# A change to a kernel

A Trainium2 kernel in raw Bass. Each change is traced through the code before it is run; then its result is given, and at the end why.

## The inputs

From the reference program:

~~~python
D_MODEL = 1024
BATCH = 1
SEQ = 256
DEPTH = 2
F32 = jnp.float32
EPS = 1e-6
MEM_LEN = 256
MAX_POS_OFFSET = 1024
SSM_WIDTH = 512
SSM_GROUP = 16
SSM_GROUPS = SSM_WIDTH // SSM_GROUP
SSM_STATE = 64
DT_MIN = 1e-3
DT_MAX = 1e-1
ATT_HEAD_DIM = 64
ATT_SLOTS = 4
DIL_PAIRS = ((128, 1), (512, 4), (2048, 16))
N_DIL = len(DIL_PAIRS)
ATT_HEADS = ATT_SLOTS * N_DIL
ATT_WIDTH = ATT_HEADS * ATT_HEAD_DIM
ATT_OUT = ATT_SLOTS * ATT_HEAD_DIM
BLOCK = 128
ROPE_THETA = 10000.0
X_HEADS = 4
X_HEAD_DIM = 128
X_WIDTH = X_HEADS * X_HEAD_DIM
N_BRANCH = 3
IN_COLS = SSM_WIDTH + 3 * ATT_WIDTH + X_WIDTH + N_BRANCH * D_MODEL
D_FF = 2816
N_EXPERTS = 8
TOP_K = 2
D_FF_EXPERT = 3584
N_DENSE = (DEPTH + 1) // 2
N_MOE = DEPTH // 2
kernel_name = 'hybrid_s5_dilated_memory_moe_block'
~~~

The reference program's inputs, by name, type and shape:

~~~text
x: float32 [1, 256, 1024]
mem: float32 [1, 256, 1024]
positions: int32 [1, 256]
norm_mix: float32 [2, 1024]
w_in: float32 [2, 1024, 6400]
ssm_a_re: float32 [2, 32, 64]
ssm_a_im: float32 [2, 32, 64]
ssm_log_dt: float32 [2, 32]
ssm_b_re: float32 [2, 32, 64, 16]
ssm_b_im: float32 [2, 32, 64, 16]
ssm_c_re: float32 [2, 32, 16, 64]
ssm_c_im: float32 [2, 32, 16, 64]
ssm_d: float32 [2, 512]
ssm_w_glu: float32 [2, 512, 1024]
w_ssm_out: float32 [2, 512, 1024]
att_q_norm: float32 [2, 64]
att_k_norm: float32 [2, 64]
w_att_out: float32 [2, 256, 1024]
norm_mem: float32 [2, 1024]
w_mem_kv: float32 [2, 1024, 1024]
mem_q_norm: float32 [2, 128]
mem_k_norm: float32 [2, 128]
w_mem_out: float32 [2, 512, 1024]
w_o: float32 [2, 1024, 1024]
norm_ffn: float32 [2, 1024]
ffn_w_gate: float32 [1, 1024, 2816]
ffn_w_up: float32 [1, 1024, 2816]
ffn_w_down: float32 [1, 2816, 1024]
moe_w_router: float32 [1, 1024, 8]
moe_w_gate: float32 [1, 8, 1024, 3584]
moe_w_up: float32 [1, 8, 1024, 3584]
moe_w_down: float32 [1, 8, 3584, 1024]
~~~

## The kernel

This version passes the check below. Parts that the changes do not touch are left out, as marked.

~~~python
import math
from contextlib import ExitStack
import numpy as np
import concourse.bass as bass
from concourse import mybir
F32 = mybir.dt.float32
F32R = mybir.dt.float32r
I32 = mybir.dt.int32
ALU = mybir.AluOpType
ACT = mybir.ActivationFunctionType
AX = mybir.AxisListType
P = 128
BANK = 512
# ... lines 14 to 21 left out
def decoder_trunk(nc, x_in, mem_in, positions, norm_mix, w_in, a_re, a_im, log_dt, b_re, b_im,
# ... lines 23 to 25 left out
    _, SEQ, D = x_in.shape
    MEM = mem_in.shape[1]
    L = norm_mix.shape[0]
    C = SEQ // P
    KD = D // P
    COLS = w_in.shape[2]
    GROUPS, STATE = a_re.shape[1:]
# ... lines 33 to 38 left out
    HD = g_q.shape[1]
    SLOTS = w_att_out.shape[1] // HD
    DIL = (1, 4, 16)
    SPAN = 128
    NG = len(DIL)
    HEADS = NG * SLOTS
    AW = HEADS * HD
# ... lines 46 to 50 left out
    NE = router.shape[2]
# ... lines 52 to 54 left out
    KT = TILE // BANK
# ... lines 56 to 60 left out
    NF = FF // 256
    FFN_TILES = 3 * NF
# ... lines 63 to 75 stand in the diff
    ctx = ExitStack()
    sems = {}
    def sem(name):
        if name not in sems:
            sems[name] = ctx.enter_context(nc.semaphore(name))
        return sems[name]
    def buffers(stack):
        return lambda name, shape, dt=F32: stack.enter_context(nc.sbuf_tensor(name, shape, dt))
    with ctx:
        sb = buffers(ctx)
        ps = ctx.enter_context(nc.psum_tensor("ps", [P, 8, BANK], F32))
        def renamed(name, shape, dt):
            with ExitStack() as place:
                return place.enter_context(nc.sbuf_tensor(name, shape, dt))
        sb("edge", [P, 224])
        x = sb("x", [P, C, D])
        end_halves = renamed("end_halves", [P, 2, BANK], F32R)
        end_hi, end_lo = end_halves[:, 0], end_halves[:, 1]
        h_hi = renamed("h_hi", [P, C, D], F32R)
# ... lines 95 to 110 stand in the diff
        before = sb("before", [P, P])
        ramp_i = sb("ramp_i", [P, SEQ], I32)
        ramp = sb("ramp", [P, SEQ])
# ... lines 114 to 116 left out
        gains = par[:, 0:3 * L * KD].rearrange("p (i l k) -> p i l k", i=3, l=L)
# ... lines 118 to 120 left out
        rs = sb("rs", [P, 4])
        half_neg = sb("half_neg", [P, 64])
        half_pi = sb("half_pi", [P, 1])
        mark = sb("mark", [P, 1])
# ... lines 125 to 132 stand in the diff
        mask = sb("mask", [P, NG * 3 * P])
# ... lines 134 to 143 left out
        soT_lo = renamed("soT_lo", [P, KS, SEQ], F32R)
        gT = mb("gT", [P, KS, SEQ])
# ... lines 146 to 152 stand in the diff
        cT = mb("cT", [P, NJ, 2, 2 * GCH])
        pos_i = mb("pos_i", [P, C], I32)
# ... lines 155 to 202 left out
        fb = buffers(ffn)
# ... lines 204 to 211 left out
        hT_hi = buffers(dense_only)("hT_hi", [P, KD, SEQ], F32R)
        hT_lo = buffers(dense_only)("hT_lo", [P, KD, SEQ], F32R)
        dense_only.close()
# ... lines 215 to 228 stand in the diff
        xe_lo = fb("xe_lo", [P, KD, P], F32R)
        y_rows = renamed("y_rows", [P, D], F32)
        y_hi = fb("y_hi", [P, D], F32R)
        y_part = renamed("y_part", [P, D], F32)
        y_lo = fb("y_lo", [P, D], F32R)
        disp_plain = renamed("disp_plain", [P, C, 2, P], F32)
        disp = fb("disp", [P, C, 2, P], F32R)
# ... lines 236 to 242 left out
        slot_of = fb("slot_of", [P, C, NE + 1])
# ... lines 244 to 251 left out
        slot_at = fb("slot_at", [P, C, NE])
        gate_at = fb("gate_at", [P, C, NE])
# ... lines 254 to 261 stand in the diff
            return pair if isinstance(pair, int) and pair < NE // 2 else pair - (NE // 2 - 1)
        def combines_before(e):
            return e - (NE - 1)
        def hidden_place(n):
# ... lines 266 to 275 stand in the diff
            return (3, 1)[n] if odd and group == 2 else (group + 2 * n) % 4
        SHORT_ROUNDS = tuple(tuple((odd, half, g) for half in range(2) for g in range(2)) for odd in range(2))
        DOWN_ROUNDS = (((0, 0, 0), (0, 0, 1), (0, 0, 2), (0, 1, 1)),
                       ((0, 1, 2), (1, 0, 1), (0, 1, 0), (1, 0, 2)),
                       ((1, 0, 0), (1, 1, 2), (1, 1, 0), (1, 1, 1)))
        def taken_blocks(part):
            return range(part * KT, (part + 1) * KT)
        def groups(e):
            return 2 if e in SHORT else 3
        def slots(e):
            return GROUP * groups(e)
        def last_rows_of(half):
# ... lines 288 to 295 stand in the diff
            return t.rearrange("p (b i j) -> p i b j", i=4, j=2 * GROUP)
# ... lines 297 to 301 left out
        def spread(a, axis, n):
            a = a.unsqueeze(axis)
            shape = list(a.shape)
            shape[axis] = n
            return a.to_broadcast(shape)
# ... lines 307 to 377 left out
        USES, MIDDLE = tile_uses()
# ... lines 379 to 385 left out
        def mixer_use(l, i):
            name, count = USES[i]
# ... lines 388 to 418 left out
        lparams = sem("layer_params_loaded")
# ... lines 420 to 426 stand in the diff
        EARLIER = [len(range(r, MIXED, R)) for r in range(R)] + [sum(n % R == r for n in PAIRS) for r in range(R)] + [0]
        EARLIER = [count + 1 for count in EARLIER]
# ... lines 429 to 445 left out
        def _(sp):
            def load(n, src, shift=0, blocks_=None, cols_=slice(None)):
                if n >= R:
# ... lines 449 to 451 left out
                    else:
                        name, count = USES[i]
# ... lines 454 to 471 left out
            for l in range(L):
# ... lines 473 to 475 left out
                if l == 0:
                    n0 = MIX_TILES
                    def load_pair(n, f, half, shift=0):
                        rows = slice(half * KT * P, (half + 1) * KT * P)
# ... lines 480 to 482 left out
                        sp.dma_start(v[:, :, 256:BANK], up).then_inc(up_full[n % R], 16)
# ... lines 484 to 495 left out
            sp.dma_start(rt[:], router[0].rearrange("(k p) e -> p k e", p=P)).then_inc(sem("router_loaded"), 16)
            sp.wait_ge(sem("slot_used"), L * (UNITS + 2))
            sp.wait_ge(sem("probsT_ready"), L * UNITS)
            experts_at = list(range(FIXED))
            def load_order():
                sp.wait_ge(sem("routed"), 1)
# ... lines 502 to 511 stand in the diff
                    sp.wait_ge(sem("mixer_hi_ready"), 2 * L * MIX_TILES)
                elif n == KD + RD - 2:
                    sp.wait_ge(sem("columns_done"), COL_TILES * L)
# ... lines 515 to 521 left out
                sp.dma_start(place, src).then_inc(arrived[0], 16)
            def load_down(n):
                if n >= RD:
                    sp.wait_ge(sem("down_tiles_used"), n - RD + 1)
                else:
                    sp.wait_ge(sem("hidden_tiles_used"), KD + (n - 2) % RD + 1)
# ... lines 528 to 533 left out
                sp.dma_start(ring_d[:, n % RD, :].rearrange("p (k n) -> p k n", n=D), src).then_inc(full_d[n % RD], 16)
# ... lines 535 to 590 left out
        def _(pool):
            built = sem("pool_chain")
            n = [0]
            def chain(ins):
                n[0] += 1
                ins.then_inc(built, 1)
                pool.wait_ge(built, n[0])
# ... lines 598 to 670 left out
            for c in range(C):
                for g in range(NG):
                    last = nc.gpsimd.affine_select(out=gmask(c, g), in_=gmask(c, g), compare_op=ALU.is_ge, fill=NEG,
                                                   base=c * P, pattern=[[-1, (c + 1) * P]], channel_multiplier=1)
# ... lines 675 to 686 left out
            for l in range(L):
# ... lines 688 to 722 left out
                rsqrt_mean(rs[:, 2:2 + C], ss[:, 2:2 + C], D, (sem("x_squared"), 2 * l + 2), sem("x_rs"))
                if l == 0:
                    load_matrices(nc.gpsimd, 1)
                    ssm_zeros(1)
                    second_input(1)
# ... lines 728 to 778 stand in the diff
            tr = [0]
# ... lines 780 to 806 left out
            def part(n, i, tiles, lhs, k_tile, width=BANK, between=None):
# ... lines 808 to 868 left out
                        pe.wait_ge(sem("memT_scaled"), 1)
# ... lines 870 to 1190 left out
            def experts():
# ... lines 1192 to 1215 left out
                nc.tensor.matmul(ps[:, 3, 2 * NE:3 * NE], ones_r[:], sel[:, 1, :], start=False,
# ... lines 1217 to 1224 stand in the diff
                            for c in range(C):
                                last = nc.tensor.matmul(o, part_[:, c, k * P:(k + 1) * P],
                                                        disp[:, c].rearrange("p i s -> p (i s)"),
                                                        start=i == 0 and c == 0, stop=i == 1 and c == C - 1,
                                                        skip_group_check=True)
                    last.then_inc(sem("gathered"), 1)
# ... lines 1231 to 1264 left out
                    last.then_inc(sem("split_used"), 1)
# ... lines 1266 to 1293 stand in the diff
                    e, own = h // 2, h // 2 % 2 * P
                    for k in range(KD):
                        n = hidden_tiles[0]
# ... lines 1297 to 1304 stand in the diff
                        for g in range(groups(e)):
                            for i in range(4):
                                last = nc.tensor.matmul(ps[GROUP * i:GROUP * (i + 1), banks + g, 0:BLOCK].rearrange(
# ... lines 1308 to 1310 left out
                                                        skip_group_check=True)
                        last.then_inc(sem("hidden_tiles_used"), 1)
                def gate_columns(h):
                    if h == 1:
                        pe.wait_ge(sem("gates_ready"), 1)
                    elif h > 1:
                        pe.wait_ge(sem("products_ready"), h)
# ... lines 1318 to 1322 left out
                def down_columns(h, part):
                    e = h // 2
                    pe.wait_ge(sem("aT_ready"), h + 1)
                    if h % 2 == 0 and part == 0 and e > 0:
                        pe.wait_ge(sem("y_taken"), e)
                    for i in ((0, 1, 2), (3, 4, 5, 6))[part]:
# ... lines 1329 to 1331 left out
                        pe.wait_ge(full_d[n % RD], 16 * (EARLIER[n % RD] + n // RD + 1))
                        w = ring_d[:, n % RD, :].rearrange("p (k n) -> p k n", n=D)
                        for round_ in down_rounds(e):
                            for q, (odd, half, g) in enumerate(round_):
                                only = g == 2
                                last = nc.tensor.matmul(ps[GROUP * q:GROUP * (q + 1), 4 + half, :],
# ... lines 1338 to 1340 left out
                                                        stop=end and (only or odd == 1), skip_group_check=True)
# ... lines 1342 to 1348 stand in the diff
                            last = nc.tensor.transpose(ps[:, 2, col:col + P], disp_plain[:, c, half, :], ident[:])
# ... lines 1350 to 1362 left out
                def first_pass():
# ... lines 1364 to 1374 stand in the diff
                            taken_transposes(*rows_at(h))
# ... lines 1376 to 1379 left out
                def expert(pair, odd, last_one):
# ... lines 1381 to 1391 left out
                    def step(f, shift, first, between=None, gathers=None):
# ... lines 1393 to 1395 left out
                        if gathers == 1:
                            pe.wait_ge(sem("xe_scaled"), 2 * gathers_before(pair + 1) + 1)
# ... lines 1398 to 1422 left out
                def first_gather():
# ... lines 1424 to 1440 stand in the diff
                    gate_first(2 * pair0 - NE)
# ... lines 1442 to 1458 left out
        def _(act):
# ... lines 1460 to 1889 left out
            def experts():
# ... lines 1891 to 1910 left out
                for c in range(C):
                    nc.scalar.activation(h_hi[:, c, :], x[:, c, :], ACT.Copy, scale=rs[:, 2 + c:3 + c]).then_inc(
                        sem("h_hi_ready"), 1)
# ... lines 1914 to 1917 left out
                def gathered_high(pair, odd, half):
                    k = slice(half * KT, (half + 1) * KT)
                    act.wait_ge(sem("xe_scaled"), 2 * gathers_before(pair) + 1 + half)
                    nc.scalar.activation(xe_hi[:, k], xe[:, k, odd * P:(odd + 1) * P], ACT.Copy).then_inc(
# ... lines 1922 to 1958 stand in the diff
                def expert(pair, odd, last_one):
# ... lines 1960 to 1968 left out
                    def act_hi(a, down_done, dst=aT_hi):
                        act.wait_ge(sem("actT_done"), a)
                        act.wait_ge(sem("split_used"), down_done)
                        nc.scalar.activation(dst[:, 0:BANK], ps[:, 2, :], ACT.Copy).then_inc(sem("aT_hi_ready"), 1)
# ... lines 1973 to 2003 left out
                def one_pass(pair0):
                    base = 2 * pair0 - NE
# ... lines 2006 to 2023 left out
        def _(dve):
# ... lines 2025 to 2027 left out
            def chain(ins):
                n[0] += 1
                ins.then_inc(done, 1)
                dve.wait_ge(done, n[0])
# ... lines 2032 to 2482 left out
                last.then_inc(sem("memT_scaled"), 1)
# ... lines 2484 to 2575 left out
            def gates_by_place():
# ... lines 2577 to 2579 left out
                for c in range(C):
                    chain(V.tensor_tensor(same, at_place[:], spread(gate[:, c, others], 1, SORTED), ALU.mult))
                    chain(V.tensor_reduce(gate_at[:, c, others], same, AX.X, ALU.add))
# ... lines 2583 to 2591 stand in the diff
                chain(V.tensor_reduce(rstat[:, 2:4], gate[:], AX.X, ALU.add))
# ... lines 2593 to 2605 stand in the diff
                    last.then_inc(sem("dispatch_ready"), 1)
                def scale_gathered(pair, half, bank=6):
                    k = slice(half * KT, (half + 1) * KT)
                    dve.wait_ge(sem("gathered"), 2 * gathers_before(pair) + 1 + half)
                    V.tensor_tensor(xe[:, k], ps[:, bank:bank + 2, :].rearrange("p b (k t) -> p (b k) t", t=2 * P),
                                    spread(gains[:, 2, 1, k], 2, 2 * P), ALU.mult).then_inc(sem("xe_scaled"), 1)
                def gathered_low(e, odd, half):
                    k = slice(half * KT, (half + 1) * KT)
                    dve.wait_ge(sem("xe_hi_ready"), 2 * e + 1 + half)
                    V.tensor_tensor(xe_lo[:, k], xe[:, k, odd * P:(odd + 1) * P], xe_hi[:, k].bitcast(F32),
                                    ALU.subtract).then_inc(sem("xe_ready"), 1)
# ... lines 2617 to 2627 left out
                def product(h):
                    dve.wait_ge(sem("hidden_tiles_used"), 2 * KD * (h + 1))
# ... lines 2630 to 2632 left out
                    for g in range(n):
                        up, gate_ = (t.rearrange("p (b j k) -> p b k j", j=GROUP, k=2)
                                     for t in (ps[:, bank + g, 0:BLOCK], gates[:, g]))
                        last = V.tensor_tensor(acts[:, g].rearrange("p (b k j) -> p b k j", k=2, j=GROUP), up, gate_,
# ... lines 2637 to 2652 stand in the diff
                        even, odd = (slice(GROUP * q, GROUP * (q + 1)) for q in (
# ... lines 2654 to 2659 left out
                        else:
                            for g in range(2):
                                q = down_quarter(1, g, 0)
# ... lines 2663 to 2682 stand in the diff
                            last = V.tensor_scalar(disp_plain[:, c, half, last_rows_of(half)], slot_ramp[:, 0:2 * GROUP],
                                                   slot_at[:, c, NE - 1:NE], None, ALU.is_equal)
                    last.then_inc(sem("dispatch_ready"), 1)
                def last_rows():
                    y = ps[:, 4:6, :].rearrange("p b n -> p (b n)")
                    for half, (high, low) in enumerate((("y_half_hi_ready", "y_half_ready"), ("y_hi_ready", "y_ready"))):
                        o = slice(half * BANK, (half + 1) * BANK)
# ... lines 2690 to 2720 stand in the diff
                    ci = combines_before(2 * pair + odd)
# ... lines 2722 to 2733 left out
                    if ahead_:
                        dve.wait_ge(sem("gathered"), 2 * gathers_before(pair) + 2)
# ... lines 2736 to 2768 left out
                def one_pass(pair0):
                    base = 2 * pair0 - NE
# ... lines 2771 to 2823 left out
~~~

## The check

Each version is built for the chip and then run in the instruction-level simulator with its race detector on. The run must end, and the outputs must be finite and agree with the reference within bounds. A version can fail by a data race, a semaphore race, a deadlock, NaN or inf, wrong values, a read of memory that it has not written, or a refusal by the build. The simulator fills memory that was never written with NaN and refuses most reads of bytes that still belong to an earlier tile. The race detector takes semaphore waits and drains, with what follows from them, as order. Queue order serves between TensorE's matmuls and transposes, except in the row-tile case below; on another engine it does not order a compute instruction's write after an earlier compute instruction's read, whatever the distance. It also counts as data races, when nothing orders them, two engines on one PSUM bank and 32-partition quadrant, reads included; two matmuls from different row tiles of one tiling mode into one bank and quadrant; and two Pool instructions in which different Q7 cores both read or both write the same 16 partitions, the cores being counted from each operand's start partition. A wait on an engine's compute instruction covers its earlier compute instructions. Most reads of SBUF or PSUM bytes last written under another tensor's name are refused, padding included.

## Change 1, to the kernel above

~~~diff
--- before.py
+++ after.py
@@ -63,13 +63,22 @@
     NFE = FE // BANK
     MOE_TILES = 6 * NFE
     CAP, GROUP = 3 * 32, 32
-    FIXED = 2
+    FIXED = 1
     SHORT = (FIXED, NE - 1)
     SORTED = NE - FIXED
     HALVES, BLOCK = 2 * NE, FE // 8
     WIDE = 4 * BLOCK
-    RH, RD = KD, 7
+    RH, RD = KD + 2, 7
     DOWN_TILES = FE // 2 // (2 * P)
+    HIDDEN = 2 * KD * HALVES - RD
+    PLACE = [m % RH for m in range(HIDDEN)]
+    ARRIVALS = [PLACE[:m + 1].count(PLACE[m]) for m in range(HIDDEN)]
+    PRIOR = [max((i for i in range(m) if PLACE[i] == PLACE[m]), default=None) for m in range(HIDDEN)]
+    def ring_index(n):
+        return n if n < KD else n - RD
+    def ring_tile(m):
+        return m if m < KD else m + RD
+    LANDED_USED = ring_tile(max(m for m in range(HIDDEN) if PLACE[m] < 3)) + 1
     assert BLOCK <= BANK and 2 * DOWN_TILES * 2 * P == FE and WIDE == 2 * DOWN_TILES * P
     assert COLS == IN_FULL * BANK + 256 and FF % 256 == 0 and FE % BANK == 0 and NF % 2 == 1
     assert FFN_TILES % H == 0 and MOE_TILES % RM == 0
@@ -95,16 +104,21 @@
         in_hi = renamed("in_hi", [P, KD, SEQ], F32R)
         h = sb("h", [P, C, D])
         xT_lo = renamed("xT_lo", [P, KD, SEQ], F32R)
+        with ExitStack() as idle_hidden:
+            buffers(idle_hidden)("hT_place", [P, WIDE])
+            gates = buffers(idle_hidden)("gates", [P, 3, BLOCK])
+            spare_place = buffers(idle_hidden)("spare_place", [P, WIDE])
         hT = sb("hT", [P, KD, SEQ])
-        normed = renamed("normed", [P, C, D], F32)
-        gates = renamed("gates", [P, 3, BLOCK], F32)
         xT_hi = sb("xT_hi", [P, KD, SEQ], F32R)
         ring_lo = renamed("ring_lo", [P, R, TILE], F32R)
         with ExitStack() as idle_ring:
             aT_last = buffers(idle_ring)("aT_last", [P, 2, BANK], F32R)
             h_lo = buffers(idle_ring)("h_lo", [P, C, D], F32R)
             xe = buffers(idle_ring)("xe", [P, KD, 2 * P])
+            taken = buffers(idle_ring)("taken", [P, D])
         last_hi, last_lo = aT_last[:, 0], aT_last[:, 1]
+        with ExitStack() as idle_ring:
+            zero_row = buffers(idle_ring)("zero_row", [1, D])
         ring = sb("ring", [P, R, TILE])
         ident = sb("ident", [P, P])
         ones = sb("ones", [P, P])
@@ -125,8 +139,7 @@
         rt = sb("rt", [P, KD, NE])
         sb("edge2", [P, 32])
         with ExitStack() as idle_memory:
-            gain_row = buffers(idle_memory)("gain_row", [P, D])
-            taken = buffers(idle_memory)("taken", [P, D])
+            memory_place = buffers(idle_memory)("memory_place", [P, WIDE])
         aT_end = renamed("aT_end", [P, 2 * DOWN_TILES, CAP], F32)
         memT = sb("memT", [P, KD, MEM])
         aT = renamed("aT", [P, 2 * DOWN_TILES, CAP], F32)
@@ -146,7 +159,7 @@
         last_ring = ExitStack()
         ring_e = buffers(last_ring)("ring_e", [P, RM - 1, TILE])
         last_ring.close()
-        ring_h = renamed("ring_h", [P, RH - 1, WIDE], F32)
+        ring_h = renamed("ring_h", [P, KD - 1, WIDE], F32)
         gT_hi = renamed("gT_hi", [P, KS, SEQ], F32R)
         bT = mb("bT", [P, NJ // 4, 2, P])
         gT_lo = renamed("gT_lo", [P, KS, SEQ], F32R)
@@ -215,14 +228,13 @@
         before_r = fb("before_r", [P, P], F32R)
         ones_r = fb("ones_r", [P, P], F32R)
         slot_ramp = fb("slot_ramp", [P, P])
-        routes = fb("routes", [P, C, NE, 4], F32R)
-        token_i = fb("token_i", [P, C], I32)
-        token = fb("token", [P, C])
-        spare_row = fb("spare_row", [P, 1])
-        slot_values = fb("slot_values", [P, 2, 2, 4])
-        row_of = fb("row_of", [P, 2])
-        row_i = fb("row_i", [P, 2, 2], I32)
-        slot_gate = fb("slot_gate", [P, 2, 2])
+        before_row = fb("before_row", [P, NE])
+        limit = fb("limit", [P, NE])
+        row_of = fb("row_of", [P, C, NE])
+        own_row = fb("own_row", [P, C, NE])
+        pick = fb("pick", [P, 2, C])
+        row_i = fb("row_i", [P, 2, C], I32)
+        weight = fb("weight", [P, 2, C])
         last_dispT = fb("last_dispT", [P, 2, C * P], F32R)
         acts = renamed("acts", [P, 3, BLOCK], F32)
         xe_hi = fb("xe_hi", [P, KD, P], F32R)
@@ -254,8 +266,8 @@
         spill = fb("spill", [P, NE])
         ffn.close()
         TURNS = MOE_TILES // RM
-        sums = nc.dram_tensor("sums", [SEQ + P, D], F32).ap()
-        rows = nc.dram_tensor("rows", [SEQ + P, D], F32).ap()
+        slot_rows = nc.dram_tensor("slot_rows", [1 + (NE - 1) * CAP, D], F32).ap()
+        landed = ring_h[:].rearrange("p r n -> p (r n)")[:, 0:2 * C * D].rearrange("p (i c d) -> p i c d", c=C, d=D)
         def by_rows(t):
             return t.rearrange("(c p) d -> p c d", p=P)
         def gathers_before(pair):
@@ -266,10 +278,12 @@
             if KD <= n < KD + RD:
                 r = (n - KD + 2) % RD
                 return ring_d[:, r, 0:WIDE], (full_d[r], 16 * EARLIER[r])
-            m = n if n < KD else n - RD
-            return hidden_tile(m % RH), (full_h[m % RH], 16 * (m // RH + 1))
+            m = ring_index(n)
+            return hidden_tile(PLACE[m]), (full_h[PLACE[m]], 16 * ARRIVALS[m])
         def hidden_tile(k):
-            return ring_h[:, k, :] if k < RH - 1 else hT[:].rearrange("p k t -> p (k t)")[:, 0:WIDE]
+            if k >= KD:
+                return (spare_place[:], memory_place[:])[k - KD]
+            return ring_h[:, k, :] if k < KD - 1 else hT[:].rearrange("p k t -> p (k t)")[:, 0:WIDE]
         def down_rounds(e):
             return DOWN_ROUNDS if groups(e) == 3 else SHORT_ROUNDS
         def down_quarter(n, group, odd):
@@ -288,8 +302,10 @@
             return slice(2 * GROUP * half, 2 * GROUP * (half + 1))
         def rows_at(h):
             return (h // 2 + 1, h % 2) if 2 <= h < HALVES - 2 else None
-        def slots_at(h):
-            return 0 if h == 1 else h // 4 + 1 if h % 4 == 2 and h < HALVES - 2 else None
+        def gathered_at(h):
+            if h == 1:
+                return FIXED
+            return h // 2 + 1 if h % 2 == 0 and 2 <= h < HALVES - 2 else None
         def activations(h):
             return aT if h < HALVES - 1 else aT_end
         def by_quarters(t):
@@ -420,7 +436,7 @@
         N_SMALL = 7
         BASE = [0, MIX_TILES + FFN_TILES]
         full_h = [sem(f"expert_tile_arrived_{r}") for r in range(RH)]
-        FIRST_PASS = [len(range(r, 2 * KD * HALVES - RD, RH)) for r in range(RH)]
+        FIRST_PASS = [PLACE.count(r) for r in range(RH)]
         full_d = [*full, *up_full, sem("last_place_arrived")]
         MIXED = BASE[1] + MIX_TILES
         PAIRS = [MIX_TILES + i for i in range(4)] + [MIX_TILES + 3 * f - 1 + i for f in range(2, NF) for i in range(2)]
@@ -502,10 +518,10 @@
                 for i in range(SORTED):
                     experts_at.append(sp.value_load(order_i[0:1, i:i + 1], min_val=0, max_val=NE - 1))
             def load_hidden(n):
-                if n >= KD + RD:
-                    before_ = n - RD - RH
-                    sp.wait_ge(sem("hidden_tiles_used"), before_ + 1 + (0 if before_ < KD else RD))
-                elif n == RH - 1:
+                in_ring = not KD <= n < KD + RD
+                if in_ring and PRIOR[ring_index(n)] is not None:
+                    sp.wait_ge(sem("hidden_tiles_used"), ring_tile(PRIOR[ring_index(n)]) + 1)
+                elif n == KD - 1:
                     sp.wait_ge(sem("logits_done"), 1)
                 elif n == KD:
                     sp.wait_ge(sem("merged_ready"), 2 * L)
@@ -728,51 +744,21 @@
                     second_output(1)
                     rotary_gains(1)
             def expert_rows():
-                pool.wait_ge(sem("memT_scaled"), 1)
-                pool.dma_start(gain_row[:], norm_ffn[1:2, :].to_broadcast([P, D])).then_inc(sem("gain_row_loaded"), 16)
-                pool.wait_ge(sem("h_ready"), C)
-                pool.wait_ge(sem("h_hi_ready"), C)
-                chain(nc.gpsimd.iota(token_i[:], pattern=[[P, C]], base=0, channel_multiplier=1))
-                chain(nc.gpsimd.tensor_copy(token[:], token_i[:]))
-                nc.gpsimd.tensor_scalar(spare_row[:], token[:, 0:1], float(SEQ), None, ALU.add)
-                nc.gpsimd.tensor_copy(routes[:, :, :, 0], spread(token[:], 2, NE))
-                nc.gpsimd.tensor_copy(routes[:, :, :, 1], ones[:, 0:C * NE].rearrange("p (c e) -> p c e", c=C)).then_inc(
-                    sem("route_rows_ready"), 1)
-                pool.dma_start(by_rows(sums[0:SEQ]), x[:]).then_inc(sem("rows_stored"), 16)
-                pool.dma_start(sums[SEQ:SEQ + P], x[:, 0, :]).then_inc(sem("rows_stored"), 16)
-                def slot_indices(pair):
-                    pool.wait_ge(sem("slot_values_taken"), pair + 1)
-                    v = slot_values[:, pair % 2]
-                    chain(nc.gpsimd.tensor_scalar(row_of[:], v[:, :, 1], -1.0, 1.0, ALU.mult, ALU.add))
-                    chain(nc.gpsimd.tensor_tensor(row_of[:], row_of[:], spare_row[:].to_broadcast([P, 2]), ALU.mult))
-                    chain(nc.gpsimd.tensor_tensor(row_of[:], row_of[:], v[:, :, 0], ALU.add))
-                    if pair > 1:
-                        pool.wait_ge(sem("rows_added"), 16 * 2 * (pair - 1))
-                    chain(nc.gpsimd.tensor_copy(row_i[:, pair % 2], row_of[:]))
-                    nc.gpsimd.tensor_tensor(slot_gate[:, pair % 2], v[:, :, 2], v[:, :, 3], ALU.add).then_inc(
-                        sem("slots_ready"), 1)
-                def row_index(e):
-                    return bass.IndirectOffsetOnAxis(row_i[0:slots(e), e // 2 % 2, e % 2:e % 2 + 1], 0)
-                pool.wait_ge(sem("rows_normed"), 1)
-                pool.dma_start(by_rows(rows[0:SEQ]), normed[:]).then_inc(sem("rows_stored"), 16)
-                pool.dma_start(rows[SEQ:SEQ + P], normed[:, 0, :]).then_inc(sem("rows_stored"), 16)
-                slot_indices(0)
-                pool.wait_ge(sem("rows_stored"), 16 * 4)
-                for e in range(NE):
-                    if e % 2 == 1 and e < NE - 1:
-                        slot_indices(e // 2 + 1)
-                    if 1 <= e < NE - 1:
-                        if e > 1:
-                            pool.wait_ge(sem("rows_transposed"), 2 * (e - 1))
-                        pool.indirect_dma_start(taken[0:slots(e + 1)], None, rows, row_index(e + 1)).then_inc(sem("rows_taken"), 16)
-                    if e > 0:
-                        pool.wait_ge(sem("rows_ready"), e)
-                        if e > 1:
-                            pool.wait_ge(sem("rows_added"), 16 * (e - 1))
-                        pool.indirect_dma_start(sums, row_index(e - 1), y_rows[0:slots(e - 1)], None, compute_op=ALU.add).then_inc(
-                            sem("rows_added"), 16)
-                pool.wait_ge(sem("rows_added"), 16 * (NE - 1))
-                pool.dma_start(x[:], by_rows(sums[0:SEQ])).then_inc(sem("x_summed"), 16)
+                pool.wait_ge(sem("h_ready"), C + 1)
+                chain(nc.gpsimd.memset(zero_row[:], 0.0))
+                pool.dma_start(slot_rows[0:1, :], zero_row[:]).then_inc(sem("rows_stored"), 16)
+                for e in range(NE - 1):
+                    pool.wait_ge(sem("y_taken"), e + 1)
+                    pool.dma_start(slot_rows[1 + e * CAP:1 + e * CAP + slots(e), :], y_rows[0:slots(e)]).then_inc(
+                        sem("rows_stored"), 16)
+                pool.wait_ge(sem("token_rows_known"), 1)
+                pool.wait_ge(sem("rows_stored"), 16 * NE)
+                pool.wait_ge(sem("hidden_tiles_used"), LANDED_USED)
+                for i in range(2):
+                    for c in range(C):
+                        pool.indirect_dma_start(landed[:, i, c], None, slot_rows,
+                                                bass.IndirectOffsetOnAxis(row_i[:, i, c:c + 1], 0)).then_inc(
+                            sem("rows_landed"), 16)
             expert_rows()
         @block.tensor
         def _(pe):
@@ -1217,8 +1203,8 @@
                                  stop=True).then_inc(sem("places_done"), 1)
                 keep_busy(4)
                 def gather(pair, half, bank=6):
-                    pe.wait_ge(sem("dispatch_ready"), pair + 2)
-                    pe.wait_ge(sem("h_ready"), C)
+                    pe.wait_ge(sem("dispatch_ready"), pair + 3)
+                    pe.wait_ge(sem("h_ready"), C + 1)
                     for k in range(half * KT, (half + 1) * KT):
                         o = ps[:, bank + k % KT // 2, k % 2 * 2 * P:(k % 2 + 1) * 2 * P]
                         for i, part_ in enumerate((h_hi, h_lo)):
@@ -1266,28 +1252,28 @@
                 def gate_first(e):
                     pe.wait_ge(sem("silu_done"), NF + NFE * e)
                     hidden(0, FFN_TILES, MOE_TILES * e, e)
-                def slot_rows(pair):
-                    pe.wait_ge(sem("dispatch_ready"), pair + 1)
-                    if pair > 0:
-                        pe.wait_ge(sem("slot_values_taken"), pair)
-                    if pair == 0:
-                        pe.wait_ge(sem("routes_ready"), 1)
-                        pe.wait_ge(sem("route_rows_ready"), 1)
-                    for i in range(2):
-                        for c in range(C):
-                            last = nc.tensor.matmul(ps[:, 3, 4 * i:4 * i + 4], disp[:, c, i, :],
-                                                    routes[:, c, 2 * pair + i, :], start=c == 0, stop=c == C - 1,
-                                                    skip_group_check=True)
-                    last.then_inc(sem("slot_values_done"), 1)
-                def taken_transposes(e, part):
-                    pe.wait_ge(sem("rows_taken"), 16 * (e - 1))
-                    if e > 2:
-                        pe.wait_ge(sem("xe_taken"), 2 * (e - 3) + part + 1)
+                def gather_rows(e):
+                    pe.wait_ge(sem("dispatch_ready"), e // 2 + 2)
+                    if e == FIXED:
+                        pe.wait_ge(sem("products_ready"), 1)
+                    else:
+                        pe.wait_ge(sem("xe_taken"), 2 * (e - FIXED) + 1)
+                    for half in range(2):
+                        o = slice(half * BANK, (half + 1) * BANK)
+                        for i, part_ in enumerate((h_hi, h_lo)):
+                            for c in range(C):
+                                last = nc.tensor.matmul(ps[:, 6 + half, :], disp[:, c, e % 2, :], part_[:, c, o],
+                                                        start=i == 0 and c == 0, stop=i == 1 and c == C - 1)
+                    last.then_inc(sem("rows_gathered"), 1)
+                def row_transposes(e, part):
                     for i, k in enumerate(taken_blocks(part)):
                         last = nc.tensor.transpose(ps[:, 6 + part, i * CAP:i * CAP + slots(e)],
                                                    taken[0:slots(e), k * P:(k + 1) * P],
                                                    ident[0:slots(e), 0:slots(e)])
-                    last.then_inc(sem("rows_transposed"), 1)
+                    return last
+                def taken_transposes(e, part):
+                    pe.wait_ge(sem("rows_taken"), e - FIXED + 2)
+                    row_transposes(e, part).then_inc(sem("rows_transposed"), 1)
                 hidden_tiles = [0]
                 down_tiles = [0]
                 def columns_product(h, banks):
@@ -1297,8 +1283,8 @@
                         hidden_tiles[0] += 1
                         if h == 0 and k % KT == 0:
                             pe.wait_ge(sem("xe_scaled"), k // KT + 1)
-                        elif h > 2 and h % 2 == 0 and k % KT == 0:
-                            pe.wait_ge(sem("xe_taken"), 2 * (e - 2) + k // KT + 1)
+                        elif h >= 2 * FIXED and h % 2 == 0 and k % KT == 0:
+                            pe.wait_ge(sem("xe_taken"), 2 * (e - FIXED) + k // KT + 2)
                         place, arrived = hidden_place(n)
                         pe.wait_ge(*arrived)
                         w = by_quarters(place)
@@ -1342,7 +1328,7 @@
                         last.then_inc(sem("down_tiles_used"), 1)
                 def last_dispatch():
                     pe.wait_ge(sem("products_ready"), HALVES)
-                    pe.wait_ge(sem("dispatch_ready"), NE // 2 + 1)
+                    pe.wait_ge(sem("dispatch_ready"), NE // 2 + 2)
                     for half in range(2):
                         for c in range(C):
                             col = (half * C + c) * P
@@ -1364,11 +1350,14 @@
                     first_gather()
                     for h in range(HALVES):
                         gate_columns(h)
-                        if slots_at(h) is not None:
-                            slot_rows(slots_at(h))
+                        if gathered_at(h) is not None:
+                            gather_rows(gathered_at(h))
                         if h > 0:
                             down_columns(h - 1, 0)
                         up_columns(h)
+                        if h == 1:
+                            for part in range(2):
+                                taken_transposes(FIXED, part)
                         if h > 0:
                             down_columns(h - 1, 1)
                         if rows_at(h) is not None:
@@ -1424,17 +1413,17 @@
                     pe.wait_ge(sem("dispatch_ready"), 1)
                     pe.wait_ge(sem("h_hi_ready"), C)
                     for half in range(2):
+                        o = slice(half * BANK, (half + 1) * BANK)
                         for i, part_ in enumerate((h_hi, h_lo)):
                             for c in range(C):
-                                if i == 1 and half == 0:
-                                    pe.wait_ge(sem("h_ready"), c + 1)
-                                for k in range(half * KT, (half + 1) * KT):
-                                    o = ps[:, 6 - 2 * half + k % KT // 2, k % 2 * 2 * P:(k % 2 + 1) * 2 * P]
-                                    last = nc.tensor.matmul(o, part_[:, c, k * P:(k + 1) * P],
-                                                            disp[:, c].rearrange("p i s -> p (i s)"),
-                                                            start=i == 0 and c == 0 and k % 2 == 0,
-                                                            stop=i == 1 and c == C - 1, skip_group_check=True)
-                        last.then_inc(sem("gathered"), 1)
+                                if i == 1:
+                                    pe.wait_ge(sem("h_ready"), c + 1 + half * (c == C - 1))
+                                last = nc.tensor.matmul(ps[:, 6 + half, :], disp[:, c, 0, :], part_[:, c, o],
+                                                        start=i == 0 and c == 0, stop=i == 1 and c == C - 1)
+                        last.then_inc(sem("rows_gathered"), 1)
+                    for half in range(2):
+                        pe.wait_ge(sem(("rows_taken", "xe_taken")[half]), 1)
+                        row_transposes(0, half).then_inc(sem("gathered"), 1)
                 def one_pass(pair0):
                     gather(pair0, 0)
                     gather(pair0, 1, 4)
@@ -1922,37 +1911,35 @@
                         sem("xe_hi_ready"), 1)
                 def gate_silu(h):
                     act.wait_ge(sem("hidden_tiles_used"), 2 * KD * h + KD)
-                    if h == 0:
-                        act.wait_ge(sem("rows_stored"), 16 * 4)
-                    else:
+                    if h > 0:
                         act.wait_ge(sem("products_ready"), h)
                     n = groups(h // 2)
                     nc.scalar.activation(gates[:, 0:n], ps[:, 0:n, 0:BLOCK], ACT.Silu).then_inc(sem("gates_ready"), 1)
                 def take_rows(e, part):
-                    act.wait_ge(sem("rows_transposed"), 2 * (e - 2) + part + 1)
+                    act.wait_ge(sem("rows_transposed"), 2 * (e - FIXED) + part + 1)
                     own = e % 2 * P
-                    nc.scalar.activation(xe[:, part * KT:(part + 1) * KT, own:own + slots(e)],
-                                         ps[:, 6 + part, 0:KT * CAP].rearrange("p (k t) -> p k t", t=CAP)[:, :, 0:slots(e)],
-                                         ACT.Copy).then_inc(sem("xe_taken"), 1)
-                def take_slots(pair):
-                    act.wait_ge(sem("slot_values_done"), pair + 1)
-                    if pair > 1:
-                        act.wait_ge(sem("slots_ready"), pair - 1)
-                    nc.scalar.activation(slot_values[:, pair % 2].rearrange("p i v -> p (i v)"), ps[:, 3, 0:8],
-                                         ACT.Copy).then_inc(sem("slot_values_taken"), 1)
+                    for i, k in enumerate(taken_blocks(part)):
+                        last = nc.scalar.activation(xe[:, k, own:own + slots(e)],
+                                                    ps[:, 6 + part, i * CAP:i * CAP + slots(e)], ACT.Copy,
+                                                    scale=gains[:, 2, 1, k:k + 1])
+                    last.then_inc(sem("xe_taken"), 1)
                 def last_rows():
                     act.wait_ge(sem("dispatchT_done"), 1)
                     nc.scalar.activation(flat(last_dispT), ps[:, 2, :], ACT.Copy).then_inc(sem("dispatchT_ready"), 1)
-                    act.wait_ge(sem("rows_added"), 16 * (NE - 1))
+                    act.wait_ge(sem("rows_stored"), 16 * NE)
                     act.wait_ge(sem("down_tiles_used"), DOWN_TILES * HALVES)
                     for half, done in enumerate(("y_half_hi_ready", "y_hi_ready")):
                         o, r = slice(half * BANK, (half + 1) * BANK), last_rows_of(half)
                         nc.scalar.activation(y_hi[r, o], ps[r, 4 + half, :], ACT.Copy).then_inc(sem(done), 1)
                 def first_pass():
+                    act.wait_ge(sem("rows_gathered"), 2)
+                    nc.scalar.activation(taken[0:slots(0), BANK:D], ps[0:slots(0), 7, :], ACT.Copy).then_inc(
+                        sem("xe_taken"), 1)
                     for h in range(HALVES):
                         gate_silu(h)
-                        if slots_at(h) is not None:
-                            take_slots(slots_at(h))
+                        if h == 1:
+                            for part in range(2):
+                                take_rows(FIXED, part)
                         if rows_at(h) is not None:
                             take_rows(*rows_at(h))
                     last_rows()
@@ -2583,9 +2570,18 @@
             def normed_rows_low(c):
                 dve.wait_ge(sem("x_rs"), 2 * L)
                 dve.wait_ge(sem("h_hi_ready"), c + 1)
-                V.scalar_tensor_tensor(out=h_lo[:, c, :], in0=x[:, c, :], scalar=rs[:, 2 + c:3 + c],
-                                       in1=h_hi[:, c, :].bitcast(F32), op0=ALU.mult, op1=ALU.subtract).then_inc(
-                                           sem("h_ready"), 1)
+                if c < C - 1:
+                    V.scalar_tensor_tensor(out=h_lo[:, c, :], in0=x[:, c, :], scalar=rs[:, 2 + c:3 + c],
+                                           in1=h_hi[:, c, :].bitcast(F32), op0=ALU.mult, op1=ALU.subtract).then_inc(
+                                               sem("h_ready"), 1)
+                    return
+                for half in range(2):
+                    o = slice(half * BANK, (half + 1) * BANK)
+                    V.scalar_tensor_tensor(out=h_lo[:, c, o], in0=x[:, c, o], scalar=rs[:, 2 + c:3 + c],
+                                           in1=h_hi[:, c, o].bitcast(F32), op0=ALU.mult, op1=ALU.subtract).then_inc(
+                                               sem("h_ready"), 1)
+                dve.wait_ge(sem("rows_gathered"), 1)
+                V.tensor_copy(taken[0:slots(0), 0:BANK], ps[0:slots(0), 6, :]).then_inc(sem("rows_taken"), 1)
             def route_weights():
                 dve.wait_ge(sem("routes_exp"), 1)
                 chain(V.tensor_tensor(gate[:], lg[:], sel[:].bitcast(F32), ALU.mult))
@@ -2593,13 +2589,28 @@
                 chain(V.reciprocal(rstat[:, 2:4], rstat[:, 2:4]))
                 chain(V.tensor_tensor(gate[:], gate[:], spread(rstat[:, 2:4], 2, NE), ALU.mult))
                 gates_by_place()
-                chain(V.tensor_copy(routes[:, :, :, 2], gate_at[:]))
-                V.tensor_tensor(routes[:, :, :, 3], gate_at[:], routes[:, :, :, 2].bitcast(F32), ALU.subtract).then_inc(
-                    sem("routes_ready"), 1)
+            def token_rows():
+                V.tensor_scalar(before_row[:], ramp[:, 0:NE], float(CAP), None, ALU.mult)
+                chain(V.memset(limit[:], float(CAP)))
+                for e in SHORT[:-1]:
+                    V.memset(limit[:, e:e + 1], float(slots(e)))
+                chain(V.memset(limit[:, NE - 1:NE], 0.0))
+                chain(V.tensor_tensor(row_of[:], slot_at[:], spread(before_row[:], 1, C), ALU.add))
+                V.scalar_tensor_tensor(out=row_of[:], in0=slot_at[:], scalar=0.0, in1=row_of[:], op0=ALU.is_gt, op1=ALU.mult)
+                chain(V.tensor_tensor(own_row[:], slot_at[:], spread(limit[:], 1, C), ALU.is_le))
+                chain(V.tensor_tensor(row_of[:], row_of[:], own_row[:], ALU.mult))
+                V.tensor_reduce(pick[:, 0], row_of[:], AX.X, ALU.max)
+                chain(V.tensor_reduce(pick[:, 1], row_of[:], AX.X, ALU.add))
+                chain(V.tensor_tensor(pick[:, 1], pick[:, 1], pick[:, 0], ALU.subtract))
+                V.tensor_copy(row_i[:], pick[:]).then_inc(sem("token_rows_known"), 1)
+                for i in range(2):
+                    chain(V.tensor_tensor(own_row[:], row_of[:], spread(pick[:, i], 2, NE), ALU.is_equal))
+                    chain(V.tensor_tensor(own_row[:], own_row[:], gate_at[:], ALU.mult))
+                    chain(V.tensor_reduce(weight[:, i], own_row[:], AX.X, ALU.add))
             def experts():
                 route()
-                def dispatch(e, of=slot_of):
-                    for i in range(2):
+                def dispatch(e, of=slot_of, own=range(2)):
+                    for i in own:
                         for c in range(C):
                             last = V.tensor_scalar(disp[:, c, i, :], slot_ramp[:], of[:, c, bass.ds(e + i, 1)],
                                                    None, ALU.is_equal)
@@ -2637,16 +2648,14 @@
                                                ALU.mult)
                     last.then_inc(sem("products_ready"), 1)
                     dve.wait_ge(sem("products_ready"), h + 1)
-                    if h == HALVES - 1:
-                        dve.wait_ge(sem("rows_transposed"), 2 * (NE - 2))
-                    elif h > 0:
+                    if 0 < h < HALVES - 1:
                         dve.wait_ge(sem("down_tiles_used"), DOWN_TILES * h)
                     V.transpose(activations(h)[:].rearrange("p b (g s) -> p g b s", g=3)[:, 0:n],
                                 acts[:, 0:n].rearrange("p g (b j) -> p g b j", j=GROUP)).then_inc(sem("aT_ready"), 1)
                 def expert_rows(e):
                     dve.wait_ge(sem("down_tiles_used"), 2 * DOWN_TILES * (e + 1))
                     if e > 0:
-                        dve.wait_ge(sem("rows_added"), 16 * e)
+                        dve.wait_ge(sem("rows_stored"), 16 * (e + 1))
                     third = slice(2 * GROUP, 3 * GROUP)
                     for half in range(2):
                         o = slice(half * BANK, (half + 1) * BANK)
@@ -2663,20 +2672,21 @@
                                 last = V.tensor_copy(y_rows[GROUP * g:GROUP * (g + 1), o],
                                                      ps[GROUP * q:GROUP * (q + 1), 5, :])
                     last.then_inc(sem("y_taken"), 1)
-                    dve.wait_ge(sem("y_taken"), e + 1)
-                    dve.wait_ge(sem("slots_ready"), e // 2 + 1)
-                    r = slice(0, slots(e))
-                    V.tensor_scalar(y_rows[r], y_rows[r], slot_gate[r, e // 2 % 2, e % 2:e % 2 + 1], None,
-                                    ALU.mult).then_inc(sem("rows_ready"), 1)
+                def add_token_rows():
+                    dve.wait_ge(sem("rows_landed"), 16 * 2 * C)
+                    for i in range(2):
+                        for c in range(C):
+                            last = V.scalar_tensor_tensor(x[:, c, :], landed[:, i, c], weight[:, i, c:c + 1], x[:, c, :],
+                                                          ALU.mult, ALU.add)
+                        chain(last)
                 def clear_last_rows():
-                    dve.wait_ge(sem("rows_added"), 16 * (NE - 1))
+                    dve.wait_ge(sem("rows_stored"), 16 * NE)
                     for y in (y_hi, y_lo):
                         for half in range(2):
                             r = last_rows_of(1 - half)
                             V.tensor_scalar(y[r, half * BANK:(half + 1) * BANK],
                                             ones[r, 0:1].to_broadcast([2 * GROUP, BANK]), 0.0, None, ALU.mult)
                 def last_dispatch():
-                    dve.wait_ge(sem("slot_values_done"), NE // 2)
                     for half in range(2):
                         for c in range(C):
                             V.memset(disp_plain[:, c, half, last_rows_of(1 - half)], 0.0)
@@ -2690,31 +2700,42 @@
                         r = last_rows_of(half)
                         dve.wait_ge(sem(high), 1)
                         V.tensor_tensor(y_lo[r, o], y[r, o], y_hi[r, o].bitcast(F32), ALU.subtract).then_inc(sem(low), 1)
-                    dve.wait_ge(sem("x_summed"), 16)
                     add_rows(NE - 1, NE - 1, ADD_BY_HALVES, gate_at)
+                def take_gathered(e):
+                    if e > FIXED:
+                        dve.wait_ge(sem("rows_transposed"), 2 * (e - FIXED))
+                    dve.wait_ge(sem("rows_gathered"), e - FIXED + 3)
+                    r = slice(0, slots(e))
+                    for half in range(2):
+                        o = slice(half * BANK, (half + 1) * BANK)
+                        last = V.tensor_copy(taken[r, o], ps[r, 6 + half, :])
+                    last.then_inc(sem("rows_taken"), 1)
                 def first_pass():
-                    dispatch(0)
+                    dispatch(0, own=range(FIXED))
                     normed_rows_low(1)
                     for half in range(2):
-                        scale_gathered(0, half, 6 - 2 * half)
-                    dve.wait_ge(sem("gain_row_loaded"), 16)
-                    for c in range(C):
-                        last = V.scalar_tensor_tensor(out=normed[:, c, :], in0=x[:, c, :], scalar=rs[:, 2 + c:3 + c],
-                                                      in1=gain_row[:], op0=ALU.mult, op1=ALU.mult)
-                    last.then_inc(sem("rows_normed"), 1)
+                        k = slice(half * KT, (half + 1) * KT)
+                        dve.wait_ge(sem("gathered"), half + 1)
+                        V.tensor_tensor(xe[:, k, 0:slots(0)],
+                                        ps[:, 6 + half, 0:KT * CAP].rearrange("p (k t) -> p k t", t=CAP)[:, :, 0:slots(0)],
+                                        spread(gains[:, 2, 1, k], 2, slots(0)), ALU.mult).then_inc(sem("xe_scaled"), 1)
                     expert_order()
+                    dispatch(0, slot_at, range(FIXED, 2))
                     route_weights()
+                    token_rows()
                     for h in range(HALVES):
                         e, odd = h // 2, h % 2
                         if odd == 0 and e % 2 == 1 and e < NE - 1:
-                            dve.wait_ge(sem("slot_values_done"), e // 2 + 1)
                             dispatch(e + 1, slot_at)
+                        if gathered_at(h) is not None:
+                            take_gathered(gathered_at(h))
                         if h == HALVES - 2:
                             last_dispatch()
                         product(h)
                         if odd == 0 and e > 0:
                             expert_rows(e - 1)
                     clear_last_rows()
+                    add_token_rows()
                     last_rows()
                 def expert(e_here, pair, odd, first_one, last_one):
                     e = 2 * pair + odd - NE
~~~

### Trace

1. The hunks, in order.
- Constants: FIXED 2→1 and RH 8→10. PLACE, ARRIVALS, PRIOR and LANDED_USED are added.
- SBUF: `idle_hidden` (hT_place, gates, spare_place) is laid under `hT` and what follows. `taken` moves into the ring and `zero_row` is new at the ring. `memory_place` lies under memT, and ring_h keeps KD-1 places.
- Small tiles for row numbers and weights replace the routes tiles.
- DRAM: `slot_rows`, with `landed` as a view of ring_h.
- SP: `load_hidden` waits by PRIOR.
- Pool: stores y_rows, then does four indirect reads.
- TensorE: gathers rows into banks 6 and 7, then transposes them.
- ScalarE: takes transposes with a gain scale and copies half of expert 0's rows.
- VectorE: splits h_lo into halves, adds `token_rows`, `take_gathered` and `add_token_rows`, and drops the aT_end and slots waits.

2. Ring arithmetic. HALVES = 16 and KD = 8, so HIDDEN = 2·8·16 − 7 = 249, with places m % 10. First trips m = 0..9 have PRIOR None. At m = 10, PRIOR is 0, so the load waits for 1. At m = 18, PRIOR is 8 and ring_tile(8) = 15, so it waits for 16. The last, m = 248, has PRIOR 238, tile 245, and waits for 246. ARRIVALS counts uses of that place, and FIRST_PASS follows it. These counts agree.

3. `landed` takes 2·2·1024 = 4096 floats of ring_h. WIDE = 4·448 = 1792, so it lies in places 0 to 2 (5376 floats). The last m in those places is 242, tile 249, so LANDED_USED = 250. Pool waits for exactly that before the indirect DMAs, and no later tile lands there. It is a view under ring_h's own name, so the name rule is met.

4. Is rows_stored met by the wrong DMAs? The zero row gives 16 and row e another 16. VectorE before writing y_rows for e = 1 waits for 32, and the only DMAs then issued are the zero row and row 0. For e = 6 it waits for 112, from seven issued. Store e waits for y_taken e+1, so no later DMA can fill a count. Pool's 16·NE = 128 is zero plus seven.

5. Banks 6 and 7 with `taken`. For expert 0, half 0 is copied by VectorE after rows_gathered 1 and half 1 by ScalarE after 2. The transposes wait for rows_taken 1 and xe_taken 1 before they overwrite each bank. For expert 1 PE waits for products_ready 1, which follows VectorE's reads of the transposes. VectorE overwrites `taken` after rows_gathered 3, a PE increment after expert 0's transposes. For e = 2 PE waits for xe_taken 3, both parts of expert 1 plus the early copy. Both close.

6. disp reuse. dispatch(2) at h = 2 follows take_gathered(1) at h = 1, which waited for rows_gathered, so PE has finished reading. Dispatch_ready: 1, then 2, then 3 for experts 2 and 3; e//2 + 2 agrees.

7. token_rows on VectorE. The unchained before_row, row_of product and first pick reduction are each followed by a chained instruction whose wait covers them. row_i is an int32 copy signalled to Pool. Rows beyond a limit are multiplied to 0, which names the stored zero row, so no unwritten DRAM row is named.

8. aT_end lies on memory_place now. Place 9 is last m = 239, tile 246. The last product waits for hidden_tiles_used 256, so dropping the old wait leaves no reader there.

9. Placement of spare_place, in floats from the start of hT. hT_place covers 0..1792, gates 1792..3136 (3·448 = 1344), spare_place 3136..4928. hT has 8·256 = 2048 and xT_hi 2048, so the ring begins at 4096. spare_place therefore runs 832 floats into the ring, 3328 bytes. The last old readers of xT_hi and the ring are PE work before the router logits, and SP waited for logits_done at n = 7, so that side closes.

10. What else lies at the ring's first 832 floats in this pass? aT_last sits at 4096..5120, and h_lo, xe and taken start past it, so they are clear. zero_row is opened in a second `with ExitStack() as idle_ring`, after the first has closed, so it starts at 4096 too and covers 4096..5120 in partition 0. The overlap is floats 4096..4928 of partition 0.

11. Are zero_row's accesses ordered against the loads of place 8? Pool: `pool.wait_ge(sem("h_ready"), C + 1)`, then `memset(zero_row[:], 0.0)`, then the DMA to slot_rows. SP: tile n = 15 is m = 8, PRIOR None. It is neither n == 7, 8 nor 13, so it takes no wait in the printed chain; earlier waits on SP are logits_done, merged_ready, mixer_hi_ready and columns_done, none of which follows Pool's memset. In the other direction, h_ready comes from VectorE's h_lo work and implies nothing about full_h[8]. Lines 515 to 521 are left out and unchanged by the diff; the printed lines name no wait on either the memset or the store.

12. Consequence. Tile 15 is expert 0's last tile, used by PE after xe_scaled, thus after h_ready. If the DMA landed first, the memset zeroes 832 weights of partition 0 and PE reads bytes under another name. If the memset came first, SP's write is unordered with it and with the DMA read of zero_row. On each schedule the DMA write and Pool's write touch the same bytes with nothing between. The Trainium skill's DMA page gives completion semaphores as the author's ordering for DMAs, and none is waited on here.

13. Weighing. The counts for hidden tiles, rows, banks and landed close. The pair zero_row and spare_place does not, and it is met early, at the memset or the load, before PE's read of tile 15 could be refused. The forecast is a data race in SBUF; a refused read of a renamed tile is the second possibility.

Verdict before the run: it fails with a data race (chance of passing: 10 in 100).

### Result

The version failed with a data race.

~~~text
RaceCondition: Single-core race (core 0)
WRITE(zero_row) without proper synchronization with prior op WRITE(spare_place) that updates expert_tile_arrived_8 to 16, but this WRITE only waited on expert_tile_arrived_8 >= 0. The prior op is SDMA packets on HWDGE queue of SP (qSPDynamicHW) engines 0,1,2,3,4,5,6,7,8,9,10,11,12,13,14,15 (#163 on engine 0).
Prior Instruction I-300 :  SP DMACopy out=[dt.float32@spare_place_set:[[1792, 128], [1, 1792]]] in=[dt.float32@in_moe_w_up_set+3211264:[[3584, 128], [1, 1792]]] queue=qSPDynamicHW mode=Copy oob_is_err=True cce_op=AluOpType.bypass single_packet=False ant_dge_precooked=True  update:S[expert_tile_arrived_8]+=16
Current Instruction I-3122 :  PL Memset wait:S[h_ready]>=3 out=[dt.float32@zero_row_set:[[1024, 1], [1, 1024]]] mode=Const constant=0  update:S[pool_chain]++1
~~~

## Trying a fix

Steps 10 to 12 found this fault. Pool's memset I-3122 of `zero_row` waits only for `h_ready` 3, while SP's I-300 fills `spare_place`, signalling `expert_tile_arrived_8`. Tile 15 takes no wait in `load_hidden`; it has to follow the zero row's store.

~~~diff
--- before.py
+++ after.py
@@ -522,4 +522,6 @@
                 if in_ring and PRIOR[ring_index(n)] is not None:
                     sp.wait_ge(sem("hidden_tiles_used"), ring_tile(PRIOR[ring_index(n)]) + 1)
+                elif n == ring_tile(KD):
+                    sp.wait_ge(sem("rows_stored"), 16)
                 elif n == KD - 1:
                     sp.wait_ge(sem("logits_done"), 1)
~~~

`ring_tile(KD)` is 15. `rows_stored` 16 covers the store's read of `zero_row` and, through Pool's chain, the memset. The next increment needs `y_taken` 1, thus tile 15 itself, so it comes after the wait. Nothing printed before `h_ready` needs tile 15, so a deadlock is unlikely. What remains is a fault hidden by the first, likely between `landed` and left-out loads under `ring_e`, or at `memory_place`. Chance of passing: 77 in 100.

The patched version passed the check.

The run confirms that the wait at tile 15 closes the race and that no deadlock follows; the patched version was not run on a chip. It is a cure by order: the 832 floats stay shared, but memset and store are over before the load is issued. It gives up SP's freedom to load tile 15, and whatever SP issues after it, before the zero row is stored. The hidden fault that the forecast named at `landed` or `memory_place`, partly from left-out lines, did not show.

## Why change 1 failed

A DMA and an engine that write the same bytes need a semaphore wait or an explicit drain, or a chain of them, that orders them, whatever names the bytes carry; the race detector asks for it, and the Trainium skill's DMA page gives the completion semaphore as the ordering that an author has. Before the change there was no `zero_row`, and the hidden places lay in `ring_h`, `ring_d` and the first 1792 floats of `hT`, short of the ring.

A chip would be exposed too. A memset that lands after the load and before TensorE's read zeroes part of the up weights, and a load that lands between the memset and the store's read puts weights into row 0 of `slot_rows`. Which order a chip would take was not run.

The trace in hindsight. Steps 9 to 12 decided it: the layout arithmetic and the search for a wait between memset and load.

Step 12, "Tile 15 is expert 0's last tile", is false: each h takes 2·KD = 16 tiles and expert 0 has two, so tile 15 ends h = 0 and tile 31 ends expert 0.

Step 11, "earlier waits on SP are logits_done, merged_ready, mixer_hi_ready and columns_done", is false: `slot_used` and `probsT_ready` are waited on before as well. Neither is shown to follow the memset. That step leaned in part on left-out lines 515 to 521; the failing run settles that they hold no ordering wait.

Step 10 places `aT_last` at 4096..5120, so it shares the same 832 floats with `spare_place`, but the trace looks for no order between the two. The uses of `aT_last` are in left-out lines.

The refused read named second was not reported. The patched version keeps both tiles where they were and passes, so the overlap was harmful only for want of order.

To carry over. When a change adds several overlay stacks over one region, work out each new tile's start and end, neighbouring stacks included, and for every overlap find the wait or explicit drain, or the chain of them, that orders the accesses under one name against those under the other wherever one of them is a write.
